# A change to a kernel

A Trainium2 kernel in raw Bass. Each change is traced through the code before it is run; then its result is given, and at the end why.

## The inputs

From the reference program:

~~~python
D_MODEL = 1024
BATCH = 1
SEQ = 512
DEPTH = 1
HEAD_DIM = 128
MIX_WIDTH = D_MODEL
GDN_WIDTH = MIX_WIDTH // 2
RET_WIDTH = MIX_WIDTH - GDN_WIDTH
GDN_HEADS = GDN_WIDTH // HEAD_DIM
RET_HEADS = RET_WIDTH // HEAD_DIM
SHORT_CONV = 4
FFN_CONV = 3
D_FF = ((8 * D_MODEL // 3 + 255) // 256) * 256
CHUNK = 64
RET_ROPE_BASE = 10000.0
EPS = 1e-6
IN_SPLITS = (GDN_WIDTH, GDN_WIDTH, GDN_WIDTH, GDN_WIDTH, GDN_HEADS, GDN_HEADS,
             RET_WIDTH, RET_WIDTH, RET_WIDTH, RET_WIDTH)
IN_COLS = 4 * GDN_WIDTH + 2 * GDN_HEADS + 4 * RET_WIDTH
DEPTH_2 = 2
HEAD_DIM_2 = 64
Q_HEADS = 8
KV_HEADS = 2
GROUP = Q_HEADS // KV_HEADS
ATTN_WIDTH = Q_HEADS * HEAD_DIM_2
KV_WIDTH = KV_HEADS * HEAD_DIM_2
WINDOW = 128
BLOCK = 128
POOL_WIDTH = D_MODEL - ATTN_WIDTH
POOL_WINDOWS = (2, 4, 8, 16)
POOL_GROUPS = len(POOL_WINDOWS)
POOL_GC = POOL_WIDTH // POOL_GROUPS
EVEN_IN = ATTN_WIDTH + 2 * KV_WIDTH + ATTN_WIDTH + POOL_WIDTH + POOL_WIDTH
CONV_WIDTH = D_MODEL
CONV_K = 31
def setup_inputs(seed=0):
    out = dict(first_inputs(seed))
    for name, value in second_inputs(seed + 1).items():
        if name != "x":
            out[name + "_2"] = value
    return out
def setup_inputs(seed=0):
    import zlib
    import numpy as np
    out = dict(_drawn_inputs(seed))
    spreads = {}
    factors = {'gdn_norm_w': 4.504, 'mlp_norm_w': 2.939, 'a_sinks_2': 3.802, 'c_ln_b_2': 4.766}
    for name, (base, spread) in spreads.items():
        noise = np.random.default_rng([zlib.crc32(name.encode()), seed]).standard_normal(out[name].shape)
        drawn = base * np.exp(spread * noise) if base else spread * noise
        out[name] = __import__('jax').numpy.asarray(drawn.astype(out[name].dtype))
    for name, factor in factors.items():
        out[name] = (out[name] * factor).astype(out[name].dtype)
    return out
~~~

## The kernel

This version passes the check below. Parts that the changes do not touch are left out, as marked.

~~~python
import math
from contextlib import ExitStack
import numpy as np
import concourse.bass as bass
from concourse import mybir
P = 128
S = 512
D = 1024
KT = D // P
NB = S // P
H = 4
GW = H * P
# ... lines 13 to 23 left out
CK = 31
# ... lines 25 to 31 left out
MUL, ADD, SUB = ALU.mult, ALU.add, ALU.subtract
# ... lines 33 to 40 left out
NPAR = 520
U1, U2, U3, U4, U5, U6, U7, U8 = 0, 32, 40, 84, 108, 126, 134, 158
UNITS = 166
M1, M2, M3, M4, M5, M6, M7, M8 = 0, 32, 40, 84, 92, 110, 118, 143
# ... lines 45 to 51 stand in the diff
SHIFT_AFTER = 8
SQUARES_AT = {11: (0, 1), 13: (2, 3), 15: (4,), 17: (5,), 19: (6, 7)}
SUMS_AFTER = 20
REST_BANK = [4, 5, 4, 5, 6, 7, 4, 5]
# ... lines 56 to 81 left out
def m7(n):
    return M7 + n + (1 if n > SHIFT_AFTER else 0)
# ... lines 84 to 90 left out
def build(nc, a, const, out):
    ctx = ExitStack()
    with ctx:
        base = (nc.sbuf_base + 31) // 32 * 32
        def at(name, shape, dt, off):
            return nc.alloc_sbuf_tensor_at(name, shape, dt, offset=base + off)
        def sem(name):
            return ctx.enter_context(nc.semaphore(name))
# ... lines 99 to 102 left out
        AR = 65536
# ... lines 104 to 108 left out
        PAR = at("params", [P, NPAR], F32, G + 5120)
# ... lines 110 to 112 left out
        DCW = PAR[:, 272:520].rearrange("p (i t) -> p i t", i=CK)
# ... lines 114 to 181 left out
        A3 = AR + 49152
        QS = at("q_s", [P, 4, S], F32, A3)
        KS = at("k_s", [P, S], F32, A3 + 8192)
        VS = at("v_s", [P, NB, P], F32, A3 + 10240)
        GA = at("ga", [P, 4, S], F32, A3 + 12288)
        GB = at("gb", [P, 4, S], F32, A3 + 20480)
        PL = at("pooled", [P, 4, S], F32, A3 + 28672)
        ALI = at("alibi", [P, QH, 256], F32, A3 + 36864)
        SB = at("scores", [P, 2, 4, 256], F32, A3 + 45056)
        PTS = at("probs_t", [P, 4, 2, P], F32, A3 + 53248)
        MIXF = at("mix_f", [P, 8, S], F32, A3 + 57344)
        PW = at("pool_w", [P, 4, P], F32, A3 + 73728)
        UPD = at("u_pad", [P, 3, S + 16], F32, A3 + 75776)
        ITAB = at("inv_cnt", [P, 4, 16], F32, A3 + 82112)
        AS = at("att_small", [P, 8, 8], F32, A3 + 82368)
        SINK = at("sink", [P, QH], F32, A3 + 82624)
        SQ3 = at("sq3", [P, 2, S], F32, A3 + 82656)
        Y = at("y", [P, KT, S], F32, A3 + 57344)
# ... lines 200 to 207 stand in the diff
        TW0 = at("tap_w0", [P, 2, TAP_STEPS, P], F32R, A3 + 17344 + 8192)
# ... lines 209 to 214 stand in the diff
        YTOK = at("y_by_token", [P, NB, D], F32, A3 + 57344)
        WPOST = at("post_w", [P, D], F32, A3 + 75776)
        PS = ctx.enter_context(nc.psum_tensor("ps", [P, 8, S], F32))
        MX = PS[:, 4:8, :]
        MEAN = CT[:, 0, :]
# ... lines 220 to 229 left out
        bank_free = sem("bank_free")
# ... lines 231 to 235 left out
        dchain, achain, gchain = sem("dve_step"), sem("act_step"), sem("pool_step")
# ... lines 237 to 244 left out
        conv_ready, silu_done = sem("gdn_conv_ready"), sem("gdn_silu_done")
# ... lines 246 to 274 left out
        ov_filled, ov_taken = sem("att_o_filled"), sem("att_o_taken")
        pool_ready, py_filled, py_taken = sem("pooled_ready"), sem("pool_y_filled"), sem("pool_y_taken")
        ff_prod, ff_hi, ff_lo = sem("ff_product"), sem("ff_hi"), sem("ff_lo")
        sig_done = sem("sigmoid_done")
# ... lines 279 to 285 stand in the diff
        acc5_ready, dsum_ready, lnsum_filled = sem("pre1_squares_added"), sem("ln_dsum_ready"), sem("ln_sums_filled")
        ln_in, ln_done = sem("ln_in"), sem("ln_silu")
        vt_filled, vt_ready = sem("att_v_filled"), sem("att_v_ready")
        wpost_in, y_done, ysq_done = sem("post_w_in"), sem("y_block_done"), sem("y_squared")
# ... lines 290 to 293 left out
        def f32(ap):
            return ap.bitcast(F32)
# ... lines 296 to 299 left out
        def _(sp):
            def rows(w, r0, n, c0):
# ... lines 302 to 309 left out
            def pair(p, slot, w, c0, r0=0, n=8):
                m = n // 2
                for k0, kn in ((0, m), (m, n - m)):
                    sp.dma_start(RAW[:, slot, k0:k0 + kn, :], rows(w, r0 + k0 * P, kn, c0)) \
# ... lines 314 to 319 left out
            sp.dma_start(RAW[:, 0, 0:2, :], rows(w_in, 0, 2, 512)).then_inc(head_in, 16)
            sp.dma_start(RAW[:, 0, 2:4, :], rows(w_in, 2 * P, 2, 512)).then_inc(first_in[0], 16)
            x_tiles(2)
            sp.dma_start(RAW[:, 1, 0:4, :], rows(w_in, 0, 4, 768)).then_inc(first_in[1], 16)
            x_tiles(4)
            sp.dma_start(RAW[:, 0, 4:8, :], rows(w_in, 512, 4, 512)).then_inc(raw_in[0], 16)
            x_tiles(6)
            sp.dma_start(RAW[:, 1, 4:8, :], rows(w_in, 512, 4, 768)).then_inc(raw_in[1], 16)
# ... lines 328 to 331 left out
            sp.dma_start(ALD[:, 0:4], a["gdn_a_log"][0].rearrange("(a n) -> a n", a=1)
                         .broadcast_to([P, 4])).then_inc(c2_in, 16)
            sp.dma_start(ALD[:, 4:8], a["gdn_dt_bias"][0].rearrange("(a n) -> a n", a=1)
                         .broadcast_to([P, 4])).then_inc(c2_in, 16)
# ... lines 336 to 352 left out
            for p in range(16, 20):
                free_slot(p)
                c0 = (p - 16) * 256
                for k0, r0 in ((0, GW), (4, 0)):
                    sp.dma_start(RAW[:, p % 2, k0:k0 + 4, :], rows(w_out, r0, 4, c0)) \
# ... lines 358 to 370 left out
            for p in range(U5 // 2, U6 // 2):
# ... lines 372 to 381 left out
                if j == 1:
# ... lines 383 to 387 left out
                    sp.dma_start(SINK[:, :], a["a_sinks_2"][0].rearrange("(a n) -> a n", a=1)
                                 .broadcast_to([P, QH])).then_inc(ali_in, 16)
            w6 = a["ab_w_out_2"][0]
            for p in range(U6 // 2, U7 // 2):
# ... lines 392 to 397 left out
                sp.dma_start(RAW[:, p % 2, 4:8, :], rows(w6, 512, 4, c0)).then_inc(raw_in[p % 2], 16)
            w7 = a["c_w_in_2"][0]
            for p in range(U7 // 2, U7 // 2 + 8):
# ... lines 401 to 406 left out
                if j == 2:
                    sp.wait_ge(op_src, 32)
                    sp.dma_start(WPOST[:, :], a["post_norm_2"][1:2, :].broadcast_to([P, D])) \
# ... lines 410 to 446 left out
        def _(gp):
            def split_lo(n, later=0):
                gp.wait_ge(w_hi, later + n + 1)
                nc.gpsimd.tensor_tensor(ring_half(WL, n), raw_half(n), f32(ring_half(WH, n)), SUB) \
# ... lines 451 to 458 left out
            for k, hi, lo in ((0, head_hi, head_lo), (2, w_hi, w_lo)):
                for n in range(2):
                    gp.wait_ge(hi, n + 1)
                    nc.gpsimd.tensor_tensor(WL[:, n, k:k + 2, :], RAW[:, 0, k:k + 2, n * P:(n + 1) * P],
                                            f32(WH[:, n, k:k + 2, :]), SUB).then_inc(lo, 1)
            for u in range(1, 14):
                unit(u)
            gp.wait_ge(gb_ready, 1)
            gp.wait_ge(c2_in, 80)
            nc.gpsimd.tensor_tensor(LB[:, :, :], LOWER.unsqueeze(1).broadcast_to([P, 16, P]),
                                    BETA.unsqueeze(2).broadcast_to([P, 16, P]), MUL).then_inc(lb_ready, 1)
# ... lines 470 to 472 left out
            gp.wait_ge(m_ready, 1)
# ... lines 474 to 476 left out
            with gp.Fori(0, 11) as i:
                for j in range(8):
                    split_lo(2 * U3 + j, i * 8)
            def tap_parts_made():
# ... lines 481 to 497 stand in the diff
                    gp.wait_ge(acc5_ready, KT - 1)
                if k == 2:
                    gp.wait_ge(stat_filled, 6)
                if k >= 5:
                    gp.wait_ge(cv_filled, k - 3)
                for part in parts:
# ... lines 504 to 511 stand in the diff
                if i > 1:
                    gp.wait_ge(acc5_ready, i - 1)
                nc.gpsimd.tensor_tensor(ACC[:, :], SQ5[:, 0, :] if i == 1 else ACC[:, :], SQ5[:, i, :], ADD) \
# ... lines 515 to 529 left out
        def _(act):
            steps = [0]
# ... lines 532 to 535 left out
            def step(ins):
                steps[0] += 1
                ins.then_inc(achain, 1)
                act.wait_ge(achain, steps[0])
            def split_hi(n, i=None):
# ... lines 541 to 551 left out
                nc.scalar.activation(ring_half(WH, n), raw_half(n), ACT.Copy).then_inc(w_hi, 1)
# ... lines 553 to 561 left out
            def operand_hi(src, dst, scale):
                nc.scalar.activation(dst, src, ACT.Copy, scale=scale).then_inc(op_hi, 1)
# ... lines 564 to 589 left out
            for n in range(2):
                nc.scalar.activation(WH[:, n, 0:2, :], RAW[:, 0, 0:2, n * P:(n + 1) * P], ACT.Copy) \
# ... lines 592 to 595 left out
            for n in range(2):
                nc.scalar.activation(WH[:, n, 2:4, :], RAW[:, 0, 2:4, n * P:(n + 1) * P], ACT.Copy) \
# ... lines 598 to 615 left out
            def tile_silu(u):
                act.wait_ge(conv_ready, u + 1)
                d = KQ[:, u % 4, u // 4, :] if u < 8 else V[:, u - 8, :]
                nc.scalar.activation(d, d, ACT.Silu).then_inc(silu_done, 1)
            def values(c):
                act.wait_ge(tok_filled, 2 * c + 2)
                for h in range(H):
                    nc.scalar.activation(VB[:, h, :], PS[:, 5, h * P:(h + 1) * P], ACT.Copy,
                                         scale=BETA[:, 4 * c + h:4 * c + h + 1]).then_inc(tokv_ready, 1)
            def new_values(c):
                act.wait_ge(u_filled, c + 1)
                nc.scalar.activation(UU[:, :, :], PS[:, 7, :].rearrange("p (h v) -> p h v", h=H), ACT.Copy) \
                    .then_inc(u_ready, 1)
            def outputs(c):
                act.wait_ge(so_filled, 2 * c + 1)
                nc.scalar.activation(KQ[:, :, 1, c * P:(c + 1) * P],
                                     PS[:, 6, :].rearrange("p (h i) -> p h i", h=H), ACT.Copy) \
# ... lines 633 to 637 left out
            def inverse_columns(l):
                s = 1 << l
                for c in range(NB):
# ... lines 641 to 644 left out
                    nc.scalar.activation(t_, ps, ACT.Copy).then_inc(t_taken, 1)
# ... lines 646 to 658 left out
            for u in range(U1, U2):
# ... lines 660 to 712 left out
                if u == T_AT - 1:
                    act.wait_ge(tt_filled, 1)
                    nc.scalar.activation(TT[:, :, :].rearrange("p a i -> p (a i)"),
                                         MX.rearrange("p b s -> p (b s)"), ACT.Copy).then_inc(tt_ready, 1)
# ... lines 717 to 733 left out
                if u == 29:
                    act.wait_ge(bank_free, M1 + 28)
# ... lines 736 to 741 left out
                if u == 31:
# ... lines 743 to 754 left out
                    act.wait_ge(bank_free, M1 + 32)
# ... lines 756 to 778 left out
            def from_residual(k):
                act.wait_ge(bank_free, M2 + k + 1)
# ... lines 781 to 791 left out
            def gate_and_product(j, n):
# ... lines 793 to 795 left out
                else:
                    act.wait_ge(ff_prod, n + (j - 1))
                    nc.scalar.activation(ACTS[:, bass.ds(n + (j - 2), 1), 0, :]
                                         .rearrange("p a s -> p (a s)"), PRODF[:, j - 2, :], ACT.Copy) \
# ... lines 800 to 813 left out
            def from_down(k):
                act.wait_ge(bank_free, M4 + k + 1)
# ... lines 816 to 851 left out
            for u in range(U5, U6):
# ... lines 853 to 861 left out
                if j == 0:
                    act.wait_ge(vt_filled, 1)
                    nc.scalar.activation(VS[:, :, :], PS[:, 7, :].rearrange("p (b d) -> p b d", b=NB),
                                         ACT.Copy).then_inc(vt_ready, 1)
                if 2 <= j <= 9:
                    act.wait_ge(pt_filled, j - 1)
                    lo = 1 if j - 2 < 2 else 0
                    nc.scalar.activation(PTS[:, :, lo:2, :],
                                         PS[:, 6:8, :].rearrange("p b (t w i) -> p (b t) w i", t=2, w=2)
                                         [:, :, lo:2, :], ACT.Copy).then_inc(pt_ready, 1)
                if 1 <= j <= 8:
                    probs(j - 1)
                if 2 <= j <= 9:
                    b, tp = (j - 2) // 2, (j - 2) % 2
                    act.wait_ge(ov_filled, j - 1)
                    nc.scalar.activation(MIXF[:, 2 * tp:2 * tp + 2, b * P:(b + 1) * P],
                                         PS[:, 6, 0:256].rearrange("p (t i) -> p t i", t=2),
                                         ACT.Copy).then_inc(ov_taken, 1)
                if j >= 0:
                    split_second(u)
                if j == 9:
                    act.wait_ge(py_filled, 1)
                    for g in range(4):
                        nc.scalar.activation(PL[:, g, :], MX[:, g, :], ACT.Copy,
                                             scale=vec("pool_scale", g)).then_inc(py_taken, 1)
                    act.wait_ge(bank_free, M5 + 10)
# ... lines 888 to 892 left out
                if j >= 9:
                    g = j - 9
                    act.wait_ge(bank_free, M5 + 14 + g + 1)
# ... lines 896 to 898 left out
            act.wait_ge(bank_free, M5 + 18)
# ... lines 900 to 902 left out
                operand_hi(MIXF[:, 4 + g, :], XB[:, 4 + g, 0, :], 1.0)
            split_hi(2 * U6 + 4)
            split_hi(2 * U6 + 5)
            for u in range(U6, U7):
# ... lines 907 to 913 stand in the diff
            table(LN_EXP_SET)
            act.wait_ge(half_done, 2 * U7)
            square(4, KT - 1, PS[:, (M6 + KT - 1) % 4, :], SQ3[:, 1, :])
# ... lines 917 to 927 left out
                nc.scalar.activation(SQ5[:, k, :], RES[:, k, :], ACT.Square).then_inc(sq_ready, 1)
            def gated(k):
                act.wait_ge(bank_free, m7(2 * k + 1) + 1)
# ... lines 931 to 948 stand in the diff
                    act.wait_ge(lsq_added, max(1, k - 2))
                nc.scalar.activation(LSQ[:, k % 2, :], CV[:, k, :], ACT.Square).then_inc(lsq_ready, 1)
            def ln_tile(k):
                act.wait_ge(ln_in, k + 1)
                nc.scalar.activation(CV[:, k, :], CV[:, k, :], ACT.Silu, bias=vec("ln_b", k),
                                     scale=vec("ln_g", k)).then_inc(ln_done, 1)
            def ln_operand(k):
                act.wait_ge(op_src, 32 + k + 1)
                operand_hi(CV[:, k, :], XB[:, k, 0, :], 1.0)
            for n in range(24):
# ... lines 959 to 964 stand in the diff
                if n >= 4:
                    if n - 1 < 16 and n % 2 == 0:
                        gated(n // 2 - 1)
                    if n - 1 >= 16:
# ... lines 969 to 976 stand in the diff
                    table(LN_EXP_SET)
                    act.wait_ge(var_ready, 1)
                    step(nc.scalar.activation(LOGVAR, ACC[:, :], ACT.Ln, bias=CB[:, 0:1]))
# ... lines 980 to 990 left out
            def x_by_token(k):
                act.wait_ge(rest_filled, k + 1)
                nc.scalar.activation(REST[:, :, k * P:(k + 1) * P],
                                     PS[:, REST_BANK[k], :].rearrange("p (b f) -> p b f", b=NB),
                                     ACT.Copy).then_inc(rest_taken, 1)
# ... lines 996 to 1034 left out
        def _(dve):
            v = nc.vector
            steps = [0]
            late = [None]
            def step(ins):
                steps[0] += 1
                ins.then_inc(dchain, 1)
                dve.wait_ge(dchain, steps[0] if late[0] is None else late[0] + steps[0])
            def tile_done(u):
                dve.wait_ge(half_done, halves_when_done(u))
            def operand_lo(f, src, dst_lo, dst_hi, scale=1.0):
                dve.wait_ge(op_hi, f + 1)
                v.scalar_tensor_tensor(out=dst_lo, in0=src, scalar=scale, in1=f32(dst_hi), op0=MUL, op1=SUB) \
                    .then_inc(op_lo, 1)
            def accumulate(st, k, sq):
# ... lines 1050 to 1053 left out
                else:
                    dve.wait_ge(acc_done, n)
                    v.tensor_tensor(ACC[:, :], ACC[:, :], sq, ADD).then_inc(acc_done, 1)
            MX16 = MX.rearrange("p b (h i) -> p (b h) i", h=H)
            def lastdim(ap):
                return ap.unsqueeze(2).broadcast_to([P, 16, P])
# ... lines 1060 to 1076 left out
            def conv_tile(u):
# ... lines 1078 to 1080 left out
                v.tensor_tensor(x, PS[:, u % 4, :], RSTD[:, :], MUL).then_inc(bank_free, 1)
                dve.wait_ge(bank_free, u + 1)
                step(v.tensor_scalar(d, x, GCW[:, 3, t:t + 1], None, MUL))
                for i in (2, 1, 0):
                    by = 3 - i
                    ins = v.scalar_tensor_tensor(out=d[:, by:S], in0=x[:, 0:S - by], scalar=GCW[:, i, t:t + 1],
                                                 in1=d[:, by:S], op0=MUL, op1=ADD)
                    if i > 0:
                        step(ins)
                    else:
                        ins.then_inc(conv_ready, 1)
# ... lines 1092 to 1095 left out
            def rotate_first(u):
# ... lines 1097 to 1100 left out
                v.stream_shuffle(SC[:, u % 2, :], PS[:, u % 4, :], SWAP).then_inc(bank_free, 1)
            def rotate_second(u):
                h, d = rotated(u)
                dve.wait_ge(bank_free, u + 1)
                step(v.tensor_tensor(SC[:, u % 2, :], SC[:, u % 2, :], CS[:, 1, :], MUL))
                v.tensor_tensor(d, d, SC[:, u % 2, :], ADD).then_inc(rot_ready, 1)
            def level(l):
# ... lines 1108 to 1122 left out
                for c in range(NB):
                    dve.wait_ge(txp_filled, n + c + 1)
                    u_ = half(TT[0:i1, 4 * c:4 * c + 4, :], 1)
                    v.tensor_tensor(u_, u_, part(4 + c, 256), SUB).then_inc(upd_done, 1)
# ... lines 1127 to 1167 left out
            def keys(c):
# ... lines 1169 to 1174 left out
                v.tensor_tensor(KD[:, :, :], kt, KDC[:, 4 * c:4 * c + 4].unsqueeze(2)
                                .broadcast_to([P, H, P]), MUL).then_inc(tokk_ready, 1)
# ... lines 1177 to 1190 left out
            for u in range(U1, U2):
# ... lines 1192 to 1227 left out
                if u == 14:
# ... lines 1229 to 1231 left out
                    v.tensor_tensor(TT[:, :, :], MX16, lastdim(GC), SUB).then_inc(x1_ready, 1)
# ... lines 1233 to 1270 left out
                elif u == 15:
                    dve.wait_ge(rcol_ready, 1)
                    for b in range(NB):
                        v.tensor_scalar(RV[:, :, b, :], PS[:, b, :].rearrange("p (h d) -> p h d", h=H),
                                        RCOL[:, b:b + 1], None, MUL).then_inc(bank_free, 1)
# ... lines 1276 to 1286 left out
                else:
                    v.tensor_tensor(GT[:, u - 24, :], PS[:, u % 4, :], RSTD[:, :], MUL).then_inc(bank_free, 1)
                if u == 1:
# ... lines 1290 to 1292 left out
                    v.tensor_tensor(ABW[:, :, 8:16], ABR[:, :, :], f32(ABW[:, :, 0:8]), SUB).then_inc(ab_split, 1)
# ... lines 1294 to 1318 left out
            for k in range(KT):
                tile_done(U2 + k)
                dve.wait_ge(x2_in, 16)
                v.tensor_tensor(RES[:, k, :], PS[:, (M2 + k) % 4, :], XT2[:, k, :], ADD) \
                    .then_inc(bank_free, 1)
                if k >= 1:
                    after_residual(k - 1)
            dve.wait_ge(bank_free, M2 + KT)
# ... lines 1327 to 1331 left out
            with dve.Fori(0, 11) as i:
                late[0] = i * PER
                for j in range(4):
# ... lines 1335 to 1339 left out
                    v.tensor_tensor(x, PS[:, j, :], RSTD[:, :], MUL).then_inc(bank_free, 1)
                    dve.wait_ge(bank_free, i * 4 + (M3 + j + 1))
# ... lines 1342 to 1352 left out
                for j in range(2):
# ... lines 1354 to 1356 left out
                    v.tensor_tensor(act_lo, PRODF[:, j, :], f32(act_hi), SUB).then_inc(ff_lo, 1)
# ... lines 1358 to 1360 left out
            for k in range(KT):
                tile_done(U4 + 6 * (k // 2) + 4 + k % 2)
                v.tensor_tensor(RES[:, k, :], PS[:, (M4 + k) % 4, :], RES[:, k, :], ADD).then_inc(bank_free, 1)
# ... lines 1364 to 1368 left out
                else:
                    dve.wait_ge(accw_done, k)
                    v.tensor_tensor(ACCW[:, :], ACCW[:, :], SQW[:, k % 2, :], ADD).then_inc(accw_done, 1)
# ... lines 1372 to 1382 left out
            def scores(j):
# ... lines 1384 to 1387 left out
                step(v.scalar_tensor_tensor(out=sb, in0=PS[:, 4:6, :].rearrange("p a (t k) -> p (a t) k", t=2)
                                            [:, :, lo:256], scalar=HD2 ** -0.5,
                                            in1=ALI[:, 4 * tp:4 * tp + 4, lo:256], op0=MUL, op1=ADD))
# ... lines 1391 to 1393 left out
                step(v.tensor_tensor(AS[:, 3, 0:4], sink, AS[:, 0, 0:4], SUB))
                v.tensor_scalar(AS[:, 1, 0:4], AS[:, 0, 0:4], -1.0, None, MUL).then_inc(sc_ready, 1)
            def normalize(j):
# ... lines 1397 to 1399 left out
                step(v.tensor_tensor(AS[:, 4, 0:4], AS[:, 2, 0:4], AS[:, 3, 0:4], ADD))
                step(v.reciprocal(AS[:, 4, 0:4], AS[:, 4, 0:4]))
                v.tensor_tensor(sb, sb, AS[:, 4, 0:4].unsqueeze(2).broadcast_to([P, 4, 256 - lo]), MUL) \
                    .then_inc(p_ready, 1)
            def pool(g):
                src = UPD[:, 0, :]
                for i in range(g + 1):
                    dst = UPD[:, 1 + i % 2, :]
                    sh = 1 << i
                    step(v.tensor_tensor(dst[:, 16:], src[:, 16:], src[:, 16 - sh:16 + S - sh], ADD))
                    src = dst
                step(v.scalar_tensor_tensor(out=PL[:, g, :], in0=src[:, 16:], scalar=0.5 ** (g + 1),
                                            in1=UPD[:, 0, 16:], op0=MUL, op1=SUB))
                step(v.tensor_tensor(src[:, 16:32], src[:, 16:32], ITAB[:, g, :], MUL))
                v.tensor_tensor(PL[:, g, 0:16], src[:, 16:32], UPD[:, 0, 16:32], SUB).then_inc(pool_ready, 1)
            dve.wait_ge(ali_in, 64)
            for u in range(U5, U6):
# ... lines 1417 to 1426 left out
                v.tensor_tensor(dst, bank, RSTD[:, :], MUL).then_inc(bank_free, 1)
                if j == 7:
                    normalize(j)
                if 10 <= n < 14:
                    dve.wait_ge(bank_free, M5 + n + 1)
# ... lines 1432 to 1448 left out
            def post(st, name, f, yt):
                dve.wait_ge(rstd_ready, st + 1)
                made = {}
                def scaled_tile(k):
                    if k >= 2:
                        dve.wait_ge(op_src, 24 + k - 1)
                    v.scalar_tensor_tensor(out=yt[k % 2], in0=Y[:, k, :], scalar=vec(name, k),
                                           in1=RPOST, op0=MUL, op1=MUL).then_inc(dchain, 1)
                    steps[0] += 1
                    made[k] = steps[0]
                scaled_tile(0)
                for k in range(KT):
                    dve.wait_ge(dchain, made[k])
                    v.tensor_tensor(RES[:, k, :], yt[k % 2], RES[:, k, :], ADD).then_inc(op_src, 1)
# ... lines 1463 to 1466 left out
            for k in range(KT):
# ... lines 1468 to 1472 left out
                v.tensor_copy(Y[:, k, :], PS[:, (M6 + k) % 4, :]).then_inc(bank_free, 1)
# ... lines 1474 to 1477 left out
            def evict(n):
                tile_done(U7 + n)
                t = ABUF[:, n % 4, :] if n < 16 else GT3[:, n - 16, :]
                v.tensor_tensor(t, PS[:, m7(n) % 4, :], RSTD[:, :], MUL).then_inc(bank_free, 1)
            def glu(k):
                dve.wait_ge(bank_free, m7(2 * k) + 1)
                dve.wait_ge(sig_done, k + 1)
# ... lines 1485 to 1518 stand in the diff
                dve.wait_ge(centered, k + 1)
                ins = v.tensor_tensor(DSUM, CV[:, 0, :] if k == 1 else DSUM, CV[:, k, :], ADD)
                if k < KT - 1:
                    step(ins)
                else:
                    ins.then_inc(dsum_ready, 1)
            def add_ln_square(k):
# ... lines 1526 to 1528 left out
                v.tensor_tensor(SSUM, LSQ[:, 0, :] if k == 1 else SSUM, LSQ[:, k % 2, :], ADD).then_inc(lsq_added, 1)
            def ln_statistics():
# ... lines 1531 to 1534 left out
                step(v.scalar_tensor_tensor(out=ACC[:, :], in0=PS[:, 6, :], scalar=1.0 / D, in1=ACC[:, :],
                                            op0=MUL, op1=SUB))
                v.tensor_scalar(ACC[:, :], ACC[:, :], 0.0, None, ALU.max).then_inc(var_ready, 1)
            def shift(k):
                step(v.scalar_tensor_tensor(out=CV[:, k, :], in0=OFFSUM, scalar=-1.0 / D, in1=CV[:, k, :],
                                            op0=MUL, op1=ADD))
            def ln_scaled(k):
                dve.wait_ge(rstd_ready, 7)
                v.tensor_tensor(CV[:, k, :], CV[:, k, :], RLN, MUL).then_inc(ln_in, 1)
            def ln_gated(k):
                dve.wait_ge(ln_done, k + 1)
                dve.wait_ge(gate_done, 7 + k + 1)
                v.tensor_tensor(CV[:, k, :], CV[:, k, :], GT3[:, k, :], MUL).then_inc(op_src, 1)
            def ln_low(k):
# ... lines 1549 to 1572 stand in the diff
                        add_centered(2)
                    else:
                        center(k)
                        if k == 3:
# ... lines 1577 to 1609 left out
            def weighted(g, b):
                dve.wait_ge(ysq_done, 4 * g + b + 1)
                v.tensor_tensor(YTOK[:, b, g * 512:(g + 1) * 512], PS[:, (M8 + b) % 4, :],
                                WPOST[:, g * 512:(g + 1) * 512], MUL).then_inc(bank_free, 1)
            for b in range(NB):
                weighted(0, b)
            v.tensor_scalar(AS[:, 1, 0:NB], AS[:, 0, 0:NB], 1.0 / D, EPS, MUL, ADD).then_inc(yss_ready, 1)
            dve.wait_ge(rest_taken, KT)
            for b in range(NB):
# ... lines 1619 to 1622 left out
                dve.wait_ge(bank_free, M8 + 4 + b + 1)
                for g in (1, 0):
                    y = YTOK[:, b, g * 512:(g + 1) * 512]
                    v.scalar_tensor_tensor(out=y, in0=y, scalar=AS[:, 3, b:b + 1],
                                           in1=REST[:, b, g * 512:(g + 1) * 512],
                                           op0=MUL, op1=ADD).then_inc(ot_ready, 1)
        @block.tensor
        def _(pe):
# ... lines 1631 to 1634 left out
            def three(out, w_hi_, w_lo_, x_hi_, x_lo_, first, last):
                mm(out, w_hi_, x_hi_, start=first, stop=False)
                mm(out, w_hi_, x_lo_, start=False, stop=False)
                return mm(out, w_lo_, x_hi_, start=False, stop=last)
            def half_unit(n, out, X, k0, kn, first, last, fill=None, later=None, midst=None):
                for s_ in (w_hi, w_lo):
                    pe.wait_ge(s_, n + 1 if later is None else later + (n + 1))
                for k in range(kn):
# ... lines 1643 to 1646 left out
                    ins = three(out, WH[:, n % 4, k, :], WL[:, n % 4, k, :],
                                X[:, k0 + k, 0, :], X[:, k0 + k, 1, :],
                                first and k == 0, last and k == kn - 1)
# ... lines 1650 to 1657 left out
            def four_halves(m, X, fill, k0):
                for k in range(2):
                    operand(8 * fill + k0 + k)
                    for j in range(4):
                        if k == 0:
                            if k0 == 0:
                                pe.wait_ge(bank_free, m + j - 3)
# ... lines 1665 to 1677 left out
            def two_units(q, m, X, k0, j0, fill=None, midway=None):
                for k in range(4):
# ... lines 1680 to 1683 left out
                    for j in (j0, j0 + 1):
                        n = 2 * q + k0 + j
                        if k == 0:
                            if k0 == 0 and m >= 4:
                                pe.wait_ge(bank_free, m + j - 3)
# ... lines 1689 to 1697 left out
            def unit(u, m, X, fill=None, later=None, mlater=None, midway=None, between=None, third=None):
                for q in QUADS:
                    if 0 <= u - q < 4:
# ... lines 1701 to 1712 left out
                        if u == q:
                            for j in range(4):
                                if m >= 4:
                                    pe.wait_ge(bank_free, m + j - 3)
# ... lines 1717 to 1728 left out
                if m >= 4:
                    pe.wait_ge(bank_free, m - 3 if mlater is None else mlater + (m - 3))
# ... lines 1731 to 1735 left out
            def wide_half(n, X, fill=None, last_of=None):
# ... lines 1737 to 1744 left out
                for b in range(NB):
                    if k == 0:
                        pe.wait_ge(bank_free, m + b - 3)
# ... lines 1748 to 1920 left out
            for u in range(U1, U2):
# ... lines 1922 to 1949 left out
                if u == 12 or u == 13:
                    pe.wait_ge(conv_ready, 12)
# ... lines 1952 to 2027 left out
            with pe.Fori(0, 2) as i:
                for j in range(12):
                    g, t, o = j // 2 % 3, j % 2, j // 6
                    m = M4 + 2 * o + t
                    if g == 0:
                        pe.wait_ge(bank_free, i * 4 + (m - 3))
# ... lines 2034 to 2051 left out
            def scores(j):
# ... lines 2053 to 2056 left out
                for t in range(2):
                    for kv in range(2):
                        r = slice(kv * HD2, (kv + 1) * HD2)
# ... lines 2060 to 2063 left out
            def values(j):
                b = j // 2
                pe.wait_ge(pt_ready, j + 1)
                for w in range(0 if b else 1, 2):
                    for kv in range(2):
                        r = slice(kv * HD2, (kv + 1) * HD2)
# ... lines 2070 to 2072 left out
            def attend(j):
                if j == 0:
                    pe.wait_ge(bank_free, M5 + 6)
# ... lines 2076 to 2102 left out
            for _ in range(22):
                mm(PS[:, 4, 0:P], ONES[:, :], ONES[:, :], start=True, stop=True)
            def conv_part(k):
                pe.wait_ge(g_hi, k + 1)
# ... lines 2107 to 2113 stand in the diff
                    for part, g in ((0, GH), (0, GL), (1, GH)):
                        for r in range(4):
                            p = slice(32 * r, 32 * r + 32)
                            first, last = j == 0 and part == 0 and g is GH, j == TAP_STEPS - 1 and part == 1
                            w = TW0[p, part, j, :] if k == 0 else TW[p, k % 4, part, j, :]
                            ins = mm(PS[:, 4 + r, :], w,
                                     g[p, k % 2, TAP_PHASES * j:TAP_PHASES * j + S], start=first, stop=last)
                ins.then_inc(cv_filled, 1)
            def shift_mean():
                pe.wait_ge(bank_free, M7 + SHIFT_AFTER + 1 - 3)
                pe.wait_ge(shift_sum, 1)
# ... lines 2125 to 2131 stand in the diff
                mm(PS[:, 6, :], ONES[:, :], SSUM, start=True, stop=True).then_inc(lnsum_filled, 1)
            for n in range(24):
                unit(U7 + n, m7(n), XA, fill=5 if n == 0 else None)
                if n in CONV_AFTER:
                    conv_part(CONV_AFTER[n])
                if n == SHIFT_AFTER:
# ... lines 2138 to 2161 left out
def constants():
# ... lines 2163 to 2184 left out
    return {
# ... lines 2186 to 2190 left out
        "inv_cnt": np.broadcast_to((1.0 / cnt).astype(f)[None], (P, 4, 16)).copy(),
# ... lines 2192 to 2228 left out
~~~

## The check

Each version is built for the chip and then run in the instruction-level simulator with its race detector on. The run must end, and the outputs must be finite and agree with the reference within bounds. A version can fail by a data race, a semaphore race, a deadlock, NaN or inf, wrong values, a read of memory that it has not written, or a refusal by the build. The simulator fills memory that was never written with NaN and refuses most reads of bytes that still belong to an earlier tile.

## Change 1, to the kernel above

~~~diff
--- before.py
+++ after.py
@@ -45,7 +45,8 @@
 PAIRS = UNITS // 2
 FILL = {1: 0, 2: 1, 3: 2, 5: 3, 6: 4, 7: 5, 8: 6}
 TAP_PHASES = 4
-TAP_STEPS = 8
+TAP_STEPS = 7
+DIRECT = CK - TAP_PHASES * TAP_STEPS
 HEAD = TAP_PHASES * (TAP_STEPS - 1)
 GPW = S + HEAD
 CONV_AFTER = {2 * k + 4: k for k in range(KT)}
@@ -200,8 +201,8 @@
         GLU = at("glu", [P, 2, S], F32, A3)
         GH = at("glu_hi", [P, 2, GPW], F32R, A3 + 4096)
         GL = at("glu_lo", [P, 2, GPW], F32R, A3 + 8416)
-        DCWH = at("tap_hi", [P, 32, KT], F32R, A3 + 12736)
-        DCWL = at("tap_lo", [P, 32, KT], F32R, A3 + 13760)
+        DCWH = at("tap_hi", [P, CK - DIRECT, KT], F32R, A3 + 12736)
+        DCWL = at("tap_lo", [P, CK - DIRECT, KT], F32R, A3 + 13760)
         EYE32 = at("eye32", [P, 32], F32, A3 + 14784)
         CV = at("conv", [P, KT, S], F32, A3 + 17344)
         SQ5 = at("sq5", [P, KT, S], F32, AR + 16384 + 16384)
@@ -209,6 +210,7 @@
         LSQ = at("ln_sq", [P, 2, S], F32, A3 + 33728)
         GT3 = at("gate3", [P, KT, S], F32, A3 + 57344)
         TW = at("tap_w", [P, 4, 2, TAP_STEPS, P], F32R, AR + 16384)
+        PH = at("conv_phases", [P, 2, S], F32, AR + 45056)
         ABUF = at("a_buf", [P, 4, S], F32, A3 + 41920)
         CT = at("c_t", [P, 2, S], F32, A3 + 50112)
         REST = at("x_by_token", [P, NB, D], F32, A3)
@@ -279,7 +281,8 @@
         tap_rounded, tap_parts = sem("tap_hi_ready"), sem("tap_parts_ready")
         tapw_ready, glu_ready = sem("tap_weights_ready"), sem("glu_ready")
         g_hi, g_lo = sem("glu_hi_ready"), sem("glu_lo_ready")
-        cv_filled, cv_copied, cv_ready = sem("conv_filled"), sem("conv_phase_copied"), sem("conv_ready")
+        cv_filled, cv_copied, cv_ready = sem("conv_filled"), sem("conv_phases_copied"), sem("conv_ready")
+        phases_added, tile_whole = sem("conv_phases_added"), sem("conv_tile_whole")
         shift_sum, shift_filled = sem("shift_sum_ready"), sem("shift_filled")
         var_ready = sem("var_ready")
         centered, lsq_ready, lsq_added = sem("ln_centered"), sem("ln_square_ready"), sem("ln_square_added")
@@ -481,17 +484,15 @@
                 gp.wait_ge(op_hi, 40)
                 nc.gpsimd.memset(f32(GH[:, :, 0:HEAD]), 0.0).then_inc(tap_parts, 1)
                 nc.gpsimd.memset(f32(GL[:, :, 0:HEAD]), 0.0).then_inc(tap_parts, 1)
-                nc.gpsimd.memset(f32(DCWH[:, 0, :]), 0.0).then_inc(tap_parts, 1)
-                nc.gpsimd.memset(f32(DCWL[:, 0, :]), 0.0).then_inc(tap_parts, 1)
                 nc.gpsimd.tensor_copy(EYE32[:, :], IDENT[:, 0:32]).then_inc(tap_parts, 1)
                 for r in range(1, 4):
-                    gp.wait_ge(tap_parts, 4 + r)
+                    gp.wait_ge(tap_parts, 2 + r)
                     nc.gpsimd.tensor_tensor(EYE32[:, :], EYE32[:, :], IDENT[:, 32 * r:32 * r + 32], ADD) \
                         .then_inc(tap_parts, 1)
                 gp.wait_ge(tap_rounded, 1)
-                nc.gpsimd.tensor_tensor(DCWL[:, 1:32, :], DCW[:, :, :], f32(DCWH[:, 1:32, :]), SUB) \
+                nc.gpsimd.tensor_tensor(DCWL[:, :, :], DCW[:, DIRECT:CK, :], f32(DCWH[:, :, :]), SUB) \
                     .then_inc(tap_parts, 1)
-                gp.wait_ge(tap_parts, 9)
+                gp.wait_ge(tap_parts, 7)
             def tap_weights(k, parts=(0, 1)):
                 if k == 1:
                     gp.wait_ge(half_done, 2 * U7)
@@ -504,8 +505,9 @@
                     taps = (DCWH, DCWL)[part]
                     w = TW0[:, part, :, :] if k == 0 else TW[:, k % 4, part, :, :]
                     nc.gpsimd.tensor_tensor(w.rearrange("p j (q c) -> p (j q) c", c=32),
-                                            EYE32[:, :].unsqueeze(1).broadcast_to([P, 32, 32]),
-                                            f32(taps[:, :, k]).unsqueeze(2).broadcast_to([P, 32, 32]), MUL) \
+                                            EYE32[:, :].unsqueeze(1).broadcast_to([P, CK - DIRECT, 32]),
+                                            f32(taps[:, :, k]).unsqueeze(2).broadcast_to([P, CK - DIRECT, 32]),
+                                            MUL) \
                         .then_inc(tapw_ready, 1)
             def add_square(i):
                 gp.wait_ge(sq_ready, squares_before(5) + i + 1)
@@ -907,7 +909,7 @@
                 splits(u)
                 k = u - U6
                 if k == 1:
-                    nc.scalar.activation(DCWH[:, 1:32, :], DCW[:, :, :], ACT.Copy).then_inc(tap_rounded, 1)
+                    nc.scalar.activation(DCWH[:, :, :], DCW[:, DIRECT:CK, :], ACT.Copy).then_inc(tap_rounded, 1)
                 if k >= 1:
                     act.wait_ge(bank_free, M6 + k)
                     square(4, k - 1, Y[:, k - 1, :], SQ3[:, (k - 1) % 2, :])
@@ -931,18 +933,23 @@
                 b = ABUF[:, (2 * k + 1) % 4, :]
                 nc.scalar.activation(b, b, ACT.Sigmoid).then_inc(sig_done, 1)
                 act.wait_ge(glu_ready, k + 1)
-                act.wait_ge(tap_parts, 9)
+                act.wait_ge(tap_parts, 7)
                 if k >= 2:
                     act.wait_ge(cv_filled, k - 1)
                 nc.scalar.activation(GH[:, k % 2, HEAD:], GLU[:, k % 2, :], ACT.Copy).then_inc(g_hi, 1)
             def gate_silu(n):
                 act.wait_ge(bank_free, m7(n) + 1)
                 nc.scalar.activation(GT3[:, n - 16, :], GT3[:, n - 16, :], ACT.Silu).then_inc(gate_done, 1)
-            def last_phase(k):
+            def later_phases(k):
                 act.wait_ge(cv_filled, k + 1)
+                if k > 0:
+                    act.wait_ge(phases_added, k)
                 for r in range(4):
-                    nc.scalar.activation(CV[32 * r:32 * r + 32, k, :], PS[96:128, 4 + r, :], ACT.Copy) \
-                        .then_inc(cv_copied, 1)
+                    rows = slice(32 * r, 32 * r + 32)
+                    nc.scalar.activation(CV[rows, k, :], PS[96:128, 4 + r, :], ACT.Copy).then_inc(cv_copied, 1)
+                    for q in (2, 1):
+                        nc.scalar.activation(PH[rows, q - 1, :], PS[32 * q:32 * q + 32, 4 + r, :], ACT.Copy) \
+                            .then_inc(cv_copied, 1)
             def ln_square(k):
                 act.wait_ge(centered, k + 1)
                 if k >= 2:
@@ -959,6 +966,8 @@
                 u = U7 + n
                 if n >= 3:
                     split_hi(2 * u + 3)
+                if n - 1 in CONV_AFTER:
+                    later_phases(CONV_AFTER[n - 1])
                 if n == 3:
                     stat(5)
                     gated(0)
@@ -969,8 +978,6 @@
                         gate_silu(n - 1)
                 if n >= 2:
                     split_hi(2 * u + 4)
-                if n in CONV_AFTER:
-                    last_phase(CONV_AFTER[n])
                 for k in SQUARES_AT.get(n, ()):
                     ln_square(k)
                 if n == 21:
@@ -1485,34 +1492,44 @@
                 if k >= 2:
                     dve.wait_ge(g_hi, k - 1)
                     dve.wait_ge(g_lo, k - 1)
+                    dve.wait_ge(tile_whole, k - 1)
                 v.tensor_tensor(GLU[:, k % 2, :], ABUF[:, 2 * k % 4, :], ABUF[:, (2 * k + 1) % 4, :], MUL) \
                     .then_inc(glu_ready, 1)
                 dve.wait_ge(glu_ready, k + 1)
                 dve.wait_ge(g_hi, k + 1)
-                dve.wait_ge(tap_parts, 9)
+                dve.wait_ge(tap_parts, 7)
                 if k >= 2:
                     dve.wait_ge(cv_filled, k - 1)
                 v.tensor_tensor(GL[:, k % 2, HEAD:], GLU[:, k % 2, :], f32(GH[:, k % 2, HEAD:]), SUB) \
                     .then_inc(g_lo, 1)
             def add_phases(k):
-                first = steps[0]
-                for q in (2, 1, 0):
+                late_by = TAP_PHASES - 1
+                for r in range(4):
+                    dve.wait_ge(cv_copied, 12 * k + 3 * r + 3)
+                    y = CV[32 * r:32 * r + 32, k, late_by:S]
+                    v.tensor_tensor(y, PS[0:32, 4 + r, 0:S - late_by], y, ADD).then_inc(cv_ready, 1)
+                dve.wait_ge(cv_ready, 4 * k + 4)
+                for q in (2, 1):
                     late_by = TAP_PHASES - 1 - q
-                    for r in range(4):
-                        if q == 2:
-                            dve.wait_ge(cv_copied, 4 * k + r + 1)
-                        else:
-                            dve.wait_ge(dchain, steps[0] - 3)
-                        y = CV[32 * r:32 * r + 32, k, late_by:S]
-                        ins = v.tensor_tensor(y, PS[32 * q:32 * q + 32, 4 + r, 0:S - late_by], y, ADD)
-                        if q == 0 and r == 3:
-                            ins.then_inc(cv_ready, 1)
-                        else:
-                            ins.then_inc(dchain, 1)
-                            steps[0] += 1
+                    y = CV[:, k, late_by:S]
+                    ins = v.tensor_tensor(y, PH[:, q - 1, 0:S - late_by], y, ADD)
+                    if q == 2:
+                        step(ins)
+                    else:
+                        ins.then_inc(phases_added, 1)
+                        dve.wait_ge(phases_added, k + 1)
+            def add_direct(k):
+                for i in range(DIRECT):
+                    by = CK - 1 - i
+                    y = CV[:, k, by:S]
+                    ins = v.scalar_tensor_tensor(out=y, in0=GLU[:, k % 2, 0:S - by], scalar=DCW[:, i, k:k + 1], in1=y,
+                                                 op0=MUL, op1=ADD)
+                    if i < DIRECT - 1:
+                        step(ins)
+                    else:
+                        ins.then_inc(tile_whole, 1)
             def center(k):
-                dve.wait_ge(dchain, steps[0])
-                dve.wait_ge(cv_ready, k + 1)
+                dve.wait_ge(tile_whole, k + 1)
                 v.scalar_tensor_tensor(out=CV[:, k, :], in0=CV[:, k, :], scalar=vec("dw_b", k), in1=MEAN,
                                        op0=ADD, op1=SUB).then_inc(centered, 1)
             def add_centered(k):
@@ -1549,24 +1566,27 @@
                 dve.wait_ge(op_src, 32 + k + 1)
                 operand_lo(48 + k, CV[:, k, :], XB[:, k, 1, :], XB[:, k, 0, :])
             for n in range(24):
+                if n == SHIFT_AFTER + 1:
+                    dve.wait_ge(shift_filled, 1)
+                    v.tensor_scalar(MEAN, PS[:, (M7 + SHIFT_AFTER + 1) % 4, :], 1.0 / (2 * P), None, MUL) \
+                        .then_inc(bank_free, 1)
+                    dve.wait_ge(bank_free, M7 + SHIFT_AFTER + 2)
                 evict(n)
+                if n - 1 in CONV_AFTER:
+                    k = CONV_AFTER[n - 1]
+                    add_phases(k)
+                    add_direct(k)
                 if n < 16 and n % 2 == 1:
                     glu(n // 2)
-                if n in CONV_AFTER:
-                    k = CONV_AFTER[n]
-                    add_phases(k)
+                if n - 1 in CONV_AFTER:
                     if k == 0:
-                        dve.wait_ge(cv_ready, 1)
+                        dve.wait_ge(tile_whole, 1)
                         step(v.tensor_scalar(ACC[:, :], CV[:, 0, :], vec("dw_b", 0), None, ADD))
                     elif k == 1:
-                        dve.wait_ge(cv_ready, 2)
+                        dve.wait_ge(tile_whole, 2)
                         v.scalar_tensor_tensor(out=ACC[:, :], in0=CV[:, 1, :], scalar=vec("dw_b", 1),
                                                in1=ACC[:, :], op0=ADD, op1=ADD).then_inc(shift_sum, 1)
                     elif k == 2:
-                        dve.wait_ge(shift_filled, 1)
-                        v.tensor_scalar(MEAN, PS[:, (M7 + SHIFT_AFTER + 1) % 4, :], 1.0 / (2 * P), None, MUL) \
-                            .then_inc(bank_free, 1)
-                        dve.wait_ge(bank_free, M7 + SHIFT_AFTER + 2)
                         for c in range(3):
                             center(c)
                         add_centered(1)
@@ -2107,7 +2127,7 @@
                 pe.wait_ge(g_lo, k + 1)
                 pe.wait_ge(tapw_ready, 2 * k + 2)
                 if k >= 1:
-                    pe.wait_ge(cv_ready, k)
+                    pe.wait_ge(cv_ready, 4 * k)
                 else:
                     pe.wait_ge(rstd_ready, 6)
                 for j in range(TAP_STEPS):
@@ -2125,7 +2145,7 @@
                 mm(PS[:, (M7 + SHIFT_AFTER + 1) % 4, :], ONES[:, :], ACC[:, :], start=True, stop=True) \
                     .then_inc(shift_filled, 1)
             def ln_sums():
-                pe.wait_ge(cv_ready, KT)
+                pe.wait_ge(cv_ready, 4 * KT)
                 pe.wait_ge(dsum_ready, 1)
                 mm(PS[:, 7, :], ONES[:, :], DSUM, start=True, stop=True).then_inc(lnsum_filled, 1)
                 pe.wait_ge(lsq_added, KT - 1)
~~~

### Trace

1. Hunks in order.
 - Constants: `TAP_STEPS` 8→7, new `DIRECT` = 31-28 = 3, so `HEAD` = 24 and `GPW` = 536.
 - Layout: `DCWH`/`DCWL` become [P,28,8]; new `PH` at AR+45056; `TW`, `TW0`, `GH` and `GL` shrink.
 - Semaphores: `phases_added` and `tile_whole` are new.
 - GpSimd: two memsets go, `tap_parts` counts change, weight shapes become 28×32.
 - ACT: rounding of 28 taps; `last_phase` becomes `later_phases`, with 12 copies per tile, run one trip later.
 - DVE: `glu` gains a wait, `add_phases` is rewritten, `add_direct` is new, `center` waits on `tile_whole`, and MEAN moves to before `evict(9)`.
 - PE: `cv_ready` thresholds are multiplied by four.

2. Tap arithmetic. Step j reads `g[..., 4j : 4j+S]`, and data begins at 24, so the delay is 24-4j. Phase q adds 3-q. With index t = 4j+q the total delay is 27-t. Tap t holds `DCW[DIRECT+t]`, whose required delay is 30-(3+t) = 27-t, which agrees. `add_direct` covers i = 0, 1, 2 with `by` = 30, 29, 28, the three missing delays. The last window ends at 24+512 = 536 = `GPW`. No zero tap is needed, so dropping the memsets leaves nothing unwritten: ACT fills all of `DCWH` and GpSimd all of `DCWL`.

3. Weight shapes. `TW[:, k%4, part]` is [P,7,128]; rearranged it is [P,28,32]. `EYE32` broadcast to [P,28,32] and `taps[:, :, k]` of 28 values match it.

4. `tap_parts`. Two memsets and the copy make 3. The r = 1, 2, 3 waits are 3, 4, 5 and the adds bring it to 6; `DCWL` makes 7. The GpSimd, ACT and DVE waits all read 7. Every increment comes from GpSimd, so no mixed producer exists.

5. Bytes. `TW` is 4·2·7·128·4 = 28672, from AR+16384 to AR+45056. `PH` is 4096, ending at AR+49152, which is A3. `GH` ends at 4096+4288 = 8384, below 8416; `GL` ends at 12704, below 12736. `DCWH` is 896 bytes in a 1024-byte gap.

6. Does `PH` collide with `SQ5`? `SQ5` is AR+32768..49152, so `PH` covers `SQ5[6]` and `SQ5[7]`, read by GpSimd's `add_square`. ACT's first `PH` write is at n = 5, after `act.wait_ge(cv_filled, 1)`. The matmuls of conv_part(0) follow `pe.wait_ge(rstd_ready, 6)`, the stage 5 statistic, and ACT itself runs `stat(5)` at n = 3. That statistic is built from the summed squares; its body is left out. The chain therefore puts the last square's read before the `PH` write.

7. `TW` slots moved: slot 1 is AR+23552..30720, slot 2 starts at AR+30720 and overlaps `SQ5[0..2]`, slot 3 overlaps `SQ5[2..5]`. The waits before the first write of slot 1, `half_done 2 * U7` and `acc5_ready, KT - 1`, come earlier on the same queue than slots 2 and 3. Slot 2 still follows the `stat_filled, 6` wait. Reuse at k ≥ 5 waits `cv_filled, k - 3`, tile k-4 finished.

8. PSUM banks 4..7. For tile 0, ACT increments `cv_copied` three times per r, and DVE waits 3, 6, 9, 12, so both engines have left bank 4+r in turn: DVE reads bank 4+r only after ACT's three reads of it. For tile 7, r = 3, the wait is 84+12 = 96, the total. PE's conv_part(1) waits `cv_ready, 4`, four DVE reads each behind ACT's. `ln_sums` waits 32 = 4·8, all that arrive.

9. `add_phases` values: q = 3 lands in `CV` with no delay, q = 0 is delayed 3, `PH[1]` (q = 2) by 1, `PH[0]` (q = 1) by 2. Between in-place adds stand `dve.wait_ge(cv_ready, 4 * k + 4)`, the `step`, and `phases_added, k + 1`. The Trainium skill's VectorE page warns that a same-engine read after write needs a semaphore; each is present. The two `step`s in `add_direct` and `tile_whole` before `center` finish the chain.

10. `PH` reuse: ACT tile k waits `phases_added, k`, which follows both reads of tile k-1. The old `TW0` bytes under `CV[4..7]` are rewritten only after conv 0 completed.

11. Operand rules. The quadrant adds take one PSUM and one SBUF input. The `PH` and GLU operations take two SBUF inputs starting at partition 0. ACT writes fp32 to SBUF. All are legal.

12. `GLU[k%2]` now lives until `add_direct(k)` at DVE n = 2k+5. The next writer, `glu(k+2)`, is in the same trip after it and waits `tile_whole, k + 1`. That holds for k = 0, and for k = 5 with `glu(7)` at n = 15.

13. Can the new order cycle? DVE n = 5: evict(5), tile 0, then glu(2), which needs ACT's gated(2) at n = 6. ACT n = 5 needs conv_part(0), run by PE after unit 4, whose operands come from glu(0)/gated(0). Gated(2) needs evict(5), already done. Middle, n = 7..8: `shift_sum` comes after glu(3), which needs ACT n = 8. The weight split ahead of gated(3) is half 19; with four `WH` slots it needs only unit 7 finished, and PE stands after unit 8. Last: ACT n = 19 runs `later_phases(7)` before `ln_square(6)` and `(7)`; DVE n = 19 then centers tile 7.

14. MEAN. After evict(8) `bank_free` is M7+9; the MEAN read brings M7+10, the awaited value; evict(9) gives M7+11 = m7(9)+1. shift_mean has been issued after unit 8, and its `shift_sum` comes from DVE n = 7. First use is `center(0)` at n = 9.

15. Square sums. ACT 11 needs `centered` 2, from DVE n = 9. ACT 13 needs 4, from DVE 11. ACT 15 needs 5, from DVE 13. ACT 17 needs 6, from DVE 15, after glu(7), which waits only for ACT 16. The placement of `add_ln_square` is in left-out lines. A cycle would need tile 1's add to sit in the k = 4 block, behind glu(6); the printed `if k == 3:` opens a special case there, but its body is unseen. This remains the open point.

16. Weighing: no printed line yields a race, an unwritten read or a wrong tap. The riskiest new access is `PH` over `SQ5[6..7]`, closed by `stat(5)` and `rstd_ready, 6` ahead of conv 0. The remaining risk is a wait cycle through the square sums. The forecast is that the version will pass.

Verdict before the run: it passes the check (chance of passing: 84 in 100).

### Result

The version passed the check.

## Why change 1 passed

A near version failed with a data race:

~~~text
RaceCondition: Single-core race (core 0)
WRITE(glu_127) without proper synchronization with prior op READ(glu_127) which is DVE instruction #745, but this WRITE is only synchronized with DVE instructions through #744.
[cut]
~~~

From that version to this one:

~~~diff
--- before.py
+++ after.py
@@ -1493,4 +1493,5 @@
                     dve.wait_ge(g_hi, k - 1)
                     dve.wait_ge(g_lo, k - 1)
+                    dve.wait_ge(tile_whole, k - 1)
                 v.tensor_tensor(GLU[:, k % 2, :], ABUF[:, 2 * k % 4, :], ABUF[:, (2 * k + 1) % 4, :], MUL) \
                     .then_inc(glu_ready, 1)
@@ -1566,4 +1567,9 @@
                 operand_lo(48 + k, CV[:, k, :], XB[:, k, 1, :], XB[:, k, 0, :])
             for n in range(24):
+                if n == SHIFT_AFTER + 1:
+                    dve.wait_ge(shift_filled, 1)
+                    v.tensor_scalar(MEAN, PS[:, (M7 + SHIFT_AFTER + 1) % 4, :], 1.0 / (2 * P), None, MUL) \
+                        .then_inc(bank_free, 1)
+                    dve.wait_ge(bank_free, M7 + SHIFT_AFTER + 2)
                 evict(n)
                 if n - 1 in CONV_AFTER:
@@ -1582,8 +1588,4 @@
                                                in1=ACC[:, :], op0=ADD, op1=ADD).then_inc(shift_sum, 1)
                     elif k == 2:
-                        dve.wait_ge(shift_filled, 1)
-                        v.tensor_scalar(MEAN, PS[:, (M7 + SHIFT_AFTER + 1) % 4, :], 1.0 / (2 * P), None, MUL) \
-                            .then_inc(bank_free, 1)
-                        dve.wait_ge(bank_free, M7 + SHIFT_AFTER + 2)
                         for c in range(3):
                             center(c)
~~~

The place most easily broken is `GLU[:, k % 2, :]`, which `add_direct(k)` now reads. The passing kernel's last DVE reader was the `GL` subtraction, whose `g_lo` increment `glu` waits for. Here tile k's last direct add posts `tile_whole`, and `glu(k+2)` follows in the same trip, n = 2k+5. Only `dve.wait_ge(tile_whole, k - 1)` in `glu` covers that read. Without it the near version had waited, through `step`, for the second direct add but not the third. Its message fits: a write of glu synchronized through DVE #744 while #745 reads; the pair is likely `glu(2)` against tile 0's third add. The VectorE page warns of a same-engine read after write; the message shows that the race detector also asks for a wait between a read and a later write on the same queue.

The MEAN block's place prevents a second failure. After `glu(4)` at n = 9, as in the near version, `bank_free` stands at M7+10 after `evict(9)`. `glu(4)` waits `sig_done` 5, and `gated(4)` waits `m7(9) + 1` = M7+11, which needs the MEAN read behind `glu(4)`: a cycle by the code, not run, since the race was reported first. Ahead of `evict(9)` the read supplies M7+10, and `evict(9)` supplies M7+11.

On a chip. No chip run of this version is shown, and a pass in the simulator leaves that open.

The trace in hindsight. The forecast was right. Step 12 decided it: it puts `add_direct(k)` and `glu(k+2)` in one trip and closes the overlap with the `tile_whole` wait. Step 14 counts M7+9, M7+10 and M7+11 correctly but does not say that a MEAN read behind `glu(4)` would stop the kernel.

One false step, 15: "waits only for ACT 16". `glu(7)` also waits `cv_filled` 6, posted by PE after unit 14, and `tile_whole` 6; neither makes a cycle. The same step says that a cycle would need tile 1's add in the k = 4 block, which is too narrow: tile 2's add in the k = 5 block, behind `glu(7)`, would also make one, since `ln_square(4)` at ACT 15 waits `lsq_added` 2 and `glu(7)` needs ACT 16. The other numbers recount correctly, among them 28672 bytes for `TW`, 45056 for the start of `PH`, 7 for `tap_parts`, 96 for `cv_copied` and 32 for `cv_ready`.

Step 6 rested partly on the left-out statistic, step 15 on the unseen place of `add_ln_square`. The pass settles both doubts for the simulator.

To carry over. When a DVE change adds a later reader of a reused buffer, check that a wait or an explicit drain ahead of the next writer covers that reader, even on the same queue. When work moves a trip later, recount any shared counter whose increment moves with it.
